# A change to a kernel

A Trainium2 kernel in raw Bass. Each change is traced through the code before it is run; then its result is given, and at the end why.

## The inputs

From the reference program:

~~~python
D_MODEL = 1024
BATCH = 1
SEQ = 512
DEPTH = 2
CHUNK = 64
N_META = 16
Q_BLOCK = 128
ROPE_THETA = 500000.0
NORM_EPS = 1e-6
POOL_WINDOWS = (2, 4, 8, 16)
POOL_GROUP = D_MODEL // 8
POOL_WIDTH = POOL_GROUP * len(POOL_WINDOWS)
DA_HEADS = 4
DA_DIM = 64
DA_VDIM = 2 * DA_DIM
DA_QK = DA_HEADS * 2 * DA_DIM
DA_WIDTH = DA_HEADS * DA_VDIM
DA_ROPE = DA_DIM // 4
DA_SUBLN_EPS = 1e-5
RW_HEAD = 64
RW_WIDTH = D_MODEL // 2
RW_HEADS = RW_WIDTH // RW_HEAD
RW_DECAY_LORA = 64
RW_A_LORA = 64
RW_GATE_LORA = 128
RW_SHIFT_WIDTH = 3 * RW_WIDTH + RW_DECAY_LORA + RW_A_LORA + RW_GATE_LORA
RW_SPLITS = (RW_WIDTH, 2 * RW_WIDTH, 3 * RW_WIDTH, 3 * RW_WIDTH + RW_DECAY_LORA,
             3 * RW_WIDTH + RW_DECAY_LORA + RW_A_LORA)
RW_GN_EPS = 64e-5
N_BRANCH = 3
BRANCH_WIDTH = 512
IN_PARTS = (POOL_WIDTH, DA_QK, DA_QK, DA_WIDTH, RW_SHIFT_WIDTH, N_BRANCH * D_MODEL)
IN_WIDTH = sum(IN_PARTS)
IN_SPLITS = tuple(int(s) for s in np.cumsum(IN_PARTS)[:-1])
D_FF = 2816
def setup_inputs(seed=0):
    out = dict(first_inputs(seed))
    for name, value in second_inputs(seed + 1).items():
        if name != "x":
            out[name + "_2"] = value
    return out
def setup_inputs(seed=0):
    import zlib
    import numpy as np
    out = dict(_drawn_inputs(seed))
    spreads = {}
    factors = {}
    for name, (base, spread) in spreads.items():
        noise = np.random.default_rng([zlib.crc32(name.encode()), seed]).standard_normal(out[name].shape)
        drawn = base * np.exp(spread * noise) if base else spread * noise
        out[name] = jnp.asarray(drawn.astype(out[name].dtype))
    for name, factor in factors.items():
        out[name] = (out[name] * factor).astype(out[name].dtype)
    return out
~~~

## The kernel

This version passes the check below. Parts that the changes do not touch are left out, as marked.

~~~python
import math
import numpy as np
import concourse.bass as bass
from concourse import mybir
from contextlib import ExitStack
F32 = mybir.dt.float32
F32R = mybir.dt.float32r
I32 = mybir.dt.int32
ALU = mybir.AluOpType
ACT = mybir.ActivationFunctionType
AX = mybir.AxisListType
MUL, ADD, SUB, MAX, MIN = ALU.mult, ALU.add, ALU.subtract, ALU.max, ALU.min
# ... lines 13 to 15 left out
FIRST = (0, 12)
ALPHA = 2.0 ** 0.25
BRANCHES = (1, 2, 0)
NFF = 22
NB = 23
MINB = 8
def col_plan():
    at, n = {}, 0
    def add(name, w):
        nonlocal n
        at[name] = n
        n += w
# ... lines 28 to 39 left out
    at, n = {}, 0
# ... lines 41 to 43 left out
        at[name] = (n, w)
# ... lines 45 to 47 left out
        at[name] = (m, w)
# ... lines 49 to 52 left out
    at, n = const_plan()
# ... lines 54 to 76 left out
    S = np.zeros((128, T), np.float32)
# ... lines 78 to 102 left out
    def __init__(self, sem, step=1):
        self.sem, self.step, self.n, self.at, self.known = sem, step, 0, {}, False
    def done(self, key):
        self.n += self.step
        assert self.at.setdefault(key, self.n) == self.n, key
        return self.sem, self.step
# ... lines 109 to 113 left out
    def wait_ge(self, sem, value):
        if self.seen.get(sem.name, 0) < value:
            self.seen[sem.name] = value
            self.e.wait_ge(sem, value)
# ... lines 118 to 132 left out
        self.s, self.at = signals, {}
# ... lines 134 to 136 left out
    def place(self, w, key, n=1, first=0):
        if not first <= self.next <= self.lim - n:
            self.next = first
        b = self.next
        self.next += n
        assert self.at.setdefault(key, b) == b, key
        self.await_empty(w, b, n)
        return b
# ... lines 145 to 152 left out
class Slabs:
# ... lines 154 to 157 left out
    def use(self, key, pieces, ended, split=True, lo="lo_dve"):
# ... lines 159 to 166 left out
    def before(self, i):
# ... lines 168 to 181 left out
    def c(self, name):
        o, w = self.cat[name]
        return self.K[:, o:o + w]
# ... lines 185 to 207 left out
def high_parts(k, e, w, upto):
    while k.hi_at < min(upto, len(k.slabs.rows)):
        i = k.hi_at
        k.hi_at += 1
        if k.slabs.rows[i][1]:
            n, hs = k.slabs.size(i), k.slabs.rows[i][4]
            w.wait_ge(*k.s[f"w{i % NRING}"][i])
            last = k.slabs.before(i)
# ... lines 216 to 228 left out
def mm(e, out, lhsT, rhs, start, stop):
    return e.matmul(out, lhsT, rhs, start=start, stop=stop, skip_group_check=True)
# ... lines 231 to 235 left out
    nk, ins = w[0].shape[1], None
# ... lines 237 to 241 left out
def project_two(k, e, w, slabs, rhs, made, at, n=T, cut=False):
    ins = [None, None]
# ... lines 244 to 247 left out
        ins[i] = mm3(e, k.PS[:, at[i] + hi, 0:ln], tuple(v[:, q, :] for v in k.views(slabs[i])[0]), rhs(q, a, ln),
                     q == 0, q == 7)
# ... lines 250 to 260 left out
def colsum(k, e, mat, src, b, n=T, first=True, last=True):
    ins = None
    for hi, (a, ln) in enumerate(HALVES[n]):
        ins = mm(e, k.PS[:, b + hi, 0:ln], mat, src[:, a:a + ln], first, last)
    return ins
def rms_pe(k, e, w, st, dst, n, summed=True):
# ... lines 267 to 278 left out
        k.both = True
def power_act(k, e, w, name, key, out, src, scale, eps, n=T):
# ... lines 281 to 283 left out
    e.activation(k.tv(out, n), src, ACT.Ln, scale=scale, bias=k.eps[eps]).then_inc(*s.done(key + ("log",)))
    w.wait_ge(*s[key + ("log",)])
    e.activation(out, out, ACT.Exp, scale=-0.5).then_inc(*s.done(key + ("rstd",)))
def square_act(k, e, w, st, src, dst, q, made=None):
# ... lines 288 to 295 left out
def rms_act(k, e, w, st, rs, n=T):
# ... lines 297 to 313 left out
def rms_dve(k, e, w, st, src, dst, rs, gname, l, low=None):
# ... lines 315 to 394 left out
def fill_act(k, e, w, l, at):
    s, f = k.s, k.fill[l]
    slabs, events = f.log[at]
    while k.fill_at["act"] < events:
# ... lines 399 to 419 left out
        else:
            w.wait_ge(*s["pool_pe"][l, i, "out", hi])
            w.wait_ge(*s["pool_dve"][l, i, "pooled"])
            e.activation(k.UU[i][:, 16 + a:16 + a + ln], k.PS[:, 6 + hi, 0:ln], ACT.Copy,
                         scale=k.col("pool_scale", i, l)).then_inc(*s["pool_act"].done((l, i, "out", hi)))
# ... lines 425 to 433 left out
        u, src, t = k.UU[g], k.UU[g], s["pool_act"][l, g, "in", 1]
# ... lines 435 to 450 left out
STEPS = [12, 4, 5, 6, 7, 0, 1, 2, 3, 8, 9, 10, 11, 13]
DECAY = -math.exp(-0.5)
def inputs_pe(k, e, w, l):
    s, banks = k.s, k.banks
    P, A, V = s["lin_pe"], s["lin_act"], s["lin_dve"]
# ... lines 456 to 475 left out
    slab = lambda i: k.slabs.use(("lin", l, i), [("w_in", (l,), 0, 8, (16 + STEPS[i]) * 128, 128)],
# ... lines 477 to 479 left out
    two = project_two(k, e, w, slabs, k.hx, lambda q: s["part_dve"][l, "h", q], two_at, cut=True)
# ... lines 481 to 495 left out
def inputs_act(k, e, w, l):
    s, at = k.s, k.banks.at
    P, A, V = s["lin_pe"], s["lin_act"], s["lin_dve"]
    for i in range(14):
# ... lines 500 to 525 left out
        if i == 2:
            high_parts(k, e, w, k.slabs.index["wa2", l] + AHEAD)
            for n in range(4):
                for part, (name, out) in enumerate((("rw_w0", k.LD), ("rw_a0", k.AA))):
                    w.wait_ge(*P[l, "lora", n, part])
                    e.activation(k.tv(out[:, n]), k.pv(at[l, "lora", n, part]), ACT.Sigmoid,
                                 bias=k.col(name, n, l)).then_inc(*A.done((l, "lora", n, part)))
            table_act(k, e)
    w.wait_ge(*V[l, "mixed", 13])
    k.both = False
    e.activation(k.GL, k.GL, ACT.Sigmoid).then_inc(*A.done((l, "gate")))
def inputs_dve(k, e, w, l):
    s, at = k.s, k.banks.at
    P, A, V = s["lin_pe"], s["lin_act"], s["lin_dve"]
# ... lines 540 to 624 left out
def along(k, e, j, b, left, right):
    ck, cw = chunks(j)
    two = right.shape[-1] == 128
# ... lines 628 to 634 left out
    s, banks = k.s, k.banks
    P, V, A = s["core_pe"], s["core_dve"], s["core_act"]
# ... lines 637 to 643 left out
        for kind, (src, by) in enumerate(((k.Vf, "core_act"), (k.BH, "core_act"), (k.Kf, "core_act"),
                                          (k.AH, "core_dve"))):
# ... lines 646 to 707 left out
        for i, src in enumerate((2, 1, 0) if j else ()):
# ... lines 709 to 767 left out
    s, at = k.s, k.banks.at
    P, V, A = s["core_pe"], s["core_dve"], s["core_act"]
# ... lines 770 to 805 left out
    s, at = k.s, k.banks.at
    P, V, A = s["core_pe"], s["core_dve"], s["core_act"]
# ... lines 808 to 925 left out
    s, at = k.s, k.banks.at
# ... lines 927 to 931 left out
        e.scalar_tensor_tensor(out=k.tv(k.T1[:, n]), in0=k.pv(at[l, "sum", n]), scalar=-1.0 / 64,
                               in1=k.tv(k.AH[:, n]), op0=MUL, op1=ADD).then_inc(*post.done((l, "centre", n)))
# ... lines 934 to 952 left out
def attention_pe(k, e, w, l, fill):
    s, banks = k.s, k.banks
    P, V, A = s["att_pe"], s["att_dve"], s["att_act"]
# ... lines 956 to 969 left out
    for half in range(2):
# ... lines 971 to 1012 left out
    def summed(u):
        j, h = UNITS[u]
        t0, n = TILES[j]
        w.wait_ge(*A[l, "at", u])
        w.wait_ge(*A[l, "v", 1, 3])
        w.wait_ge(*V[l, "v", 1, 4])
        for kt in range(j + 1):
            kn = TILES[kt][1]
            ins = mm(e, k.PS[:, 4, 0:n], k.VTa[0:kn, kt, h * 128:h * 128 + 128], k.AT[u % 2][0:kn, kt, 0:n],
                     kt == 0, kt == j)
        ins.then_inc(*P.done((l, "summed", u)))
        banks.emptied_by(4, 2, "att_act", (l, "bd", u))
# ... lines 1025 to 1040 left out
def attention_act(k, e, w, l, fill):
    s, at = k.s, k.banks.at
    P, V, A = s["att_pe"], s["att_dve"], s["att_act"]
# ... lines 1044 to 1050 left out
    for half in range(2):
# ... lines 1052 to 1064 left out
        ins = e.copy(k.AT[u % 2][0:16, 0, 0:n], k.PS[0:16, 5, 0:n])
# ... lines 1066 to 1068 left out
    def soft(u):
# ... lines 1070 to 1079 left out
        for c in range(2):
# ... lines 1081 to 1084 left out
            ins = e.activation(dst, src, ACT.Exp, bias=sc[0:n, 6 + c:7 + c], scale=0.125,
                               accum_out=sc[0:n, 8 + c:9 + c])
# ... lines 1087 to 1117 left out
    s, at = k.s, k.banks.at
    P, V, A, G = s["att_pe"], s["att_dve"], s["att_act"], s["att_pool"]
# ... lines 1120 to 1139 left out
    for half in range(2):
# ... lines 1141 to 1200 left out
    for n, src in ((2, k.Rf), (1, k.BD)):
# ... lines 1202 to 1237 left out
def merge_pe(k, e, w, l):
    s, banks = k.s, k.banks
# ... lines 1240 to 1250 left out
    slab = lambda m: k.slabs.use(("out", l, m), [("w_out", (l,), 0, 8, m * 128, 128)], ("out_pe", (l, m)))
    rhs = lambda q, a, ln: (k.MH[:, q, t0 + a:t0 + a + ln], k.MR[:, q, t0 + a:t0 + a + ln])
    first = [slab(0), slab(1)]
    at = [banks.place(w, ("out", l, m), 2) for m in range(2)]
    two = project_two(k, e, w, first, rhs, lambda q: s["part_dve"][l, "merged", q], at, T - t0)
# ... lines 1256 to 1290 left out
def merge_dve(k, e, w, l):
    s, at = k.s, k.banks.at
    own, n_own = slice(FIRST[l], T), T - FIRST[l]
# ... lines 1294 to 1337 left out
    s, banks = k.s, k.banks
# ... lines 1339 to 1345 left out
    s, at = k.s, k.banks.at
# ... lines 1347 to 1373 left out
def ffn_pe(k, e, w, l):
    s, banks = k.s, k.banks
    rms_pe(k, e, w, ("ffn", l), lambda q: k.H[:, q], T)
    beside, rest = ada_steps(l)
    slab = lambda f, p: k.slabs.use(("up", l, f, p), [("ffn_up", (l,), 0, 8, (22 * p + f) * 128, 128)],
# ... lines 1379 to 1381 left out
    for f in range(NFF):
        if beside[f] is not None:
            ada_slab(k, beside[f])
        if f == 0:
            slabs = [slab(0, p) for p in range(2)]
            at = [banks.place(w, ("up", l, 0, p), 2) for p in range(2)]
            two = project_two(k, e, w, slabs, rhs, lambda q: s["part_dve"][l, "f", q], at, T - t0, cut=True)
        for p in range(2):
            if f == 0:
                two[p].then_inc(*s["up_pe"].done((l, f, p)))
# ... lines 1392 to 1399 left out
    for m in range(8):
# ... lines 1401 to 1405 left out
        for k0, nk in ((0, 8), (8, 8), (16, 6)):
# ... lines 1407 to 1410 left out
            project(k, e, k.views(sl)[0], 0,
                    lambda q, a, ln: tuple(x[:, T - n + a:T - n + a + ln] for x in k.gated(k0 + q)), b, n, first=k0 == 0, last=k0 == 16).then_inc(*s["down_pe"].done((l, m, k0)))
        banks.emptied_by(b, len(HALVES[n]), "down_dve", (l, m))
def ffn_act(k, e, w, l):
    s, at = k.s, k.banks.at
    A = s["ffn_act"]
    own = slice(T - k.kept[l], T)
# ... lines 1418 to 1421 left out
        k.both = False
        e.activation(k.CD, k.colr("c_2", 0, 8), ACT.Silu).then_inc(*A.done("cond"))
    def silu(f):
        w.wait_ge(*s["ffn_dve"][l, "tap", f, 0, 0])
        k.both = False
        e.activation(k.CV[f % 2][0][:, own], k.CV[f % 2][0][:, own], ACT.Silu).then_inc(*A.done((l, "silu", f)))
    def part(f):
# ... lines 1429 to 1431 left out
        e.copy(k.gated(f)[0][:, own], k.HF[:, f, own]).then_inc(*s["part_act"].done((l, "hf", f)))
# ... lines 1433 to 1448 left out
    st, src, dst = next_norm(k, l)
# ... lines 1450 to 1459 left out
def ffn_dve(k, e, w, l):
    s, at = k.s, k.banks.at
    V = s["ffn_dve"]
    n = k.kept[l]
    own = slice(T - n, T)
# ... lines 1465 to 1471 left out
    beside, rest = ada_steps(l)
    def part(f):
        w.wait_ge(*s["part_act"][l, "hf", f])
        high, low = k.gated(f)
        e.tensor_tensor(low[:, own], k.HF[:, f, own], high[:, own].bitcast(F32), SUB).then_inc(*s["part_dve"].done((l, "hf", f)))
    for f in range(NFF):
# ... lines 1478 to 1480 left out
        for p in range(2):
# ... lines 1482 to 1487 left out
            e.tensor_scalar(cv[:, own], r[:, 530 - n:530], tap(2), None, MUL).then_inc(*V.done((l, "tap", f, p, 2)))
# ... lines 1489 to 1499 left out
    st, _, squares = next_norm(k, l)
# ... lines 1501 to 1511 left out
def ffn_pool(k, e, w, l):
# ... lines 1513 to 1515 left out
    for f in range(NFF):
        w.wait_ge(*s["ffn_act"][l, "silu", f])
        w.wait_ge(*s["ffn_dve"][l, "tap", f, 1, 0])
        own = slice(T - k.kept[l], T)
        e.tensor_tensor(k.HF[:, f, own], k.CV[f % 2][0][:, own], k.CV[f % 2][1][:, own], MUL).then_inc(*s["ffn_pool"].done((l, f)))
def zero_results(k, e, w):
# ... lines 1522 to 1526 left out
    for i in range(MINB, NB):
        e.dma_start(k.ys[128 * i:128 * i + 128, :], zt).then_inc(*s["zero_results"].done("all" if i == NB - 1 else i))
def ln_pe(k, e, w, st, src, tmp, nt, made, first=0):
    s, banks = k.s, k.banks
    b = banks.place(w, (st, "sum"), 1, first)
    for q in range(nt):
        w.wait_ge(*made(q))
        ins = colsum(k, e, k.c("one"), src(q), b, 512, q == 0, q == nt - 1)
    ins.then_inc(*s["ln_pe"].done((st, "sum")))
    banks.emptied_by(b, 1, "ln_dve", (st, "centre", nt - 1))
    b = banks.place(w, (st, "var"), 1, first)
    for q in range(nt):
        w.wait_ge(*s["ln_act"][st, "square", q])
        colsum(k, e, k.c("one"), tmp(q % 2), b, 512, q == 0, q == nt - 1).then_inc(*s["ln_pe"].done((st, q)))
    banks.emptied_by(b, 1, "ln_act", (st, "log"))
def ln_act(k, e, w, st, dst, tmp, rs, nt, width, scale, shift, func=ACT.Identity, after=None):
    s = k.s
    table_act(k, e)
    for q in range(nt):
        if q >= 2:
            w.wait_ge(*s["ln_pe"][st, q - 2])
        w.wait_ge(*s["ln_dve"][st, "centre", q])
        e.activation(tmp(q % 2), dst(q), ACT.Square).then_inc(*s["ln_act"].done((st, "square", q)))
    w.wait_ge(*s["ln_pe"][st, nt - 1])
    power_act(k, e, w, "ln_act", (st,), rs, k.PS[:, k.banks.at[st, "var"], 0:512], 1.0 / width, 1e-5, 512)
    k.both = k.both and func is ACT.Identity
    for q in range(nt):
        w.wait_ge(*s["ln_dve"][st, "scaled", q])
        e.activation(dst(q), dst(q), func, scale=scale(q), bias=shift(q)).then_inc(*s["ln_act"].done((st, q)))
# ... lines 1556 to 1559 left out
def ln_dve(k, e, w, st, src, dst, rs, nt, width, after=None):
    s, at = k.s, k.banks.at
    V = s["ln_dve"]
    w.wait_ge(*s["ln_pe"][st, "sum"])
    for q in range(nt):
        e.scalar_tensor_tensor(out=dst(q), in0=k.PS[:, at[st, "sum"], 0:512], scalar=-1.0 / width, in1=src(q), op0=MUL,
                               op1=ADD).then_inc(*V.done((st, "centre", q)))
    w.wait_ge(*s["ln_act"][st, "rstd"])
    w.wait_ge(*V[st, "centre", nt - 1])
    for q in range(nt):
        e.tensor_tensor(dst(q), dst(q), rs, MUL).then_inc(*V.done((st, "scaled", q)))
        if after and q >= 2:
            after(q - 2)
# ... lines 1573 to 1583 stand in the diff
        *A.done((st, "log", i)))
    w.wait_ge(*A[st, "log", i])
    e.activation(k.stat(st, "dev", i), k.stat(st, "dev", i), ACT.Exp, scale=-0.5).then_inc(*A.done((st, "rstd", i)))
def mean_dve(k, e, w, st, i, parts, made):
    V = k.s["ln_dve"]
    a = [k.stat(st, x, i) for x in parts]
    w.wait_ge(*made)
    if len(a) == 2:
        e.tensor_tensor(a[0], a[0], a[1], ADD).then_inc(*V.done((st, "sum", i)))
        w.wait_ge(*V[st, "sum", i])
    e.tensor_scalar(k.stat(st, "mean", i), a[0], -1.0 / 1024, None, MUL).then_inc(*V.done((st, "mean", i)))
def rows_dve(k, e, w, st, i, src, tmp, dst, gain, shift, total=None):
    V = k.s["ln_dve"]
    w.wait_ge(*V[st, "mean", i])
    if i:
        w.wait_ge(*V[st, "out", i - 1])
    e.scalar_tensor_tensor(out=tmp, in0=src, scalar=k.stat(st, "mean", i), in1=gain, op0=ADD, op1=MUL).then_inc(
        *V.done((st, "centre", i)))
    w.wait_ge(*k.s["ln_act"][st, "rstd", i])
    w.wait_ge(*V[st, "centre", i])
    e.scalar_tensor_tensor(out=dst, in0=tmp, scalar=k.stat(st, "dev", i), in1=shift, op0=MUL, op1=ADD,
                           accum_out=total).then_inc(*V.done((st, "out", i)))
ORDER = [16, 20, 17, 21, 18, 22, 19, 23, 4, 5, 6, 7, 0, 1, 2, 3, 12, 13, 14, 15, 8, 9, 10, 11]
# ... lines 1607 to 1610 left out
def mixer_pe(k, e, w):
    s, banks = k.s, k.banks
# ... lines 1613 to 1615 left out
    e.transpose(k.PS[0:48, b, 0:128], k.MOD, k.c("id")).then_inc(*s["row_pe"].done("mod"))
    banks.emptied_by(b, 1, "row_dve", "mod")
    slab = lambda m: k.slabs.use(("in2", m), [("w_in_2", (0,), 0, 8, m * 128, 128)], ("in2_pe", m))
    rhs = lambda q, a, n: (k.UHm[:, q, a:a + n], k.URm[:, q, a:a + n])
    slabs = [slab(m) for m in ORDER[0:2]]
    two_at = [banks.place(w, ("in2", m)) for m in ORDER[0:2]]
    two = dict(zip(ORDER, project_two(k, e, w, slabs, rhs, lambda q: s["part_dve"]["u", q], two_at, 512)))
    for m in ORDER:
        if m in two:
            two[m].then_inc(*s["in2_pe"].done(m))
        else:
            sl = slab(m)
# ... lines 1628 to 1631 left out
    P, V, A = s["hgrn_pe"], s["hgrn_dve"], s["hgrn_act"]
    chunk = lambda c: slice(128 * c, 128 * c + 128)
    for h in range(4):
# ... lines 1635 to 1637 left out
        for c in range(4):
            ins = mm(e, k.PS[:, 4 + h, chunk(c)], k.KF[:, h, chunk(c)], k.QF[:, h, chunk(c)], True, True)
# ... lines 1640 to 1658 left out
    def gather(lev):
# ... lines 1660 to 1665 left out
        ins.then_inc(*P.done(("gather", lev)))
    scores(0)
    w.wait_ge(*A["VT", 3])
    for h in range(4):
# ... lines 1670 to 1672 left out
        ins.then_inc(*P.done(("gather", 7, h)))
# ... lines 1674 to 1701 left out
    banks.next = 4
    for h in range(4):
        b = banks.place(w, ("norm", h), 1, 4)
        w.wait_ge(*A["square", h])
        mm(e, k.PS[:, b, 0:512], k.c("one"), k.SQ[:, h], True, True).then_inc(*P.done(("norm", h)))
# ... lines 1707 to 1711 left out
def out2_pe(k, e, w):
    s, banks = k.s, k.banks
# ... lines 1714 to 1723 left out
    def slab(half, x):
# ... lines 1725 to 1732 left out
    for x in range(4):
# ... lines 1734 to 1744 left out
        if x < 3:
            ins.then_inc(*s["out2_pe"].done(("slab", x)))
# ... lines 1747 to 1755 left out
def mixer_act(k, e, w):
    s, at = k.s, k.banks.at
    A, V, P = s["hgrn_act"], s["hgrn_dve"], s["hgrn_pe"]
    def high_u(q):
        w.wait_ge(*s["ln_act"]["mod1", q])
# ... lines 1761 to 1768 left out
    for m in ORDER:
        high_parts(k, e, w, k.slabs.index["in2", m] + AHEAD)
        q, kind = m % 4, m // 4
        src, bias = k.PS[:, at["in2", m], 0:512], k.col("b_in_2", m)
        w.wait_ge(*s["in2_pe"][m])
        k.both = k.both and kind in (2, 4)
# ... lines 1775 to 1792 left out
    B = k.Bm
    e.activation(k.DEm, B[:, :, 127::128], ACT.Exp).then_inc(*A.done("decay"))
    for h in range(4):
        for c in range(3):
            ins = e.activation(k.KE[:, h, 128 * c:128 * c + 128], B[:, h, 128 * c:128 * c + 128], ACT.Exp, scale=-1.0,
                               bias=B[:, h, 128 * c + 127:128 * c + 128])
# ... lines 1799 to 1803 left out
    w.wait_ge(*P["gather", 7, 1])
    w.wait_ge(*P["scores", 0])
    e.activation(k.WW2[0], k.PS[:, 4:6, :].rearrange("p a t -> p (a t)"), ACT.Copy, scale=k.c("hm")[:, 0:1]).then_inc(
# ... lines 1807 to 1814 left out
    w.wait_ge(*P["gather", 6])
    w.wait_ge(*P["out", 3])
    for h in range(4):
        e.activation(k.SQ[:, h], k.PS[:, h, 0:512], ACT.Square).then_inc(*A.done(("square", h)))
# ... lines 1819 to 1821 left out
    def high(q):
        if q < 4:
            w.wait_ge(*V["out", q])
        else:
            w.wait_ge(*s["ln_act"]["conv", q - 4])
# ... lines 1827 to 1839 left out
    k.both = False
# ... lines 1841 to 1864 left out
def mixer_dve(k, e, w):
    s, at = k.s, k.banks.at
    A, V, P, C = s["hgrn_act"], s["hgrn_dve"], s["hgrn_pe"], s["conv_dve"]
# ... lines 1868 to 1886 left out
    taps, ready, last = [0] * 4, 0, 0
    def conv(n):
        nonlocal last
        for _ in range(n):
# ... lines 1891 to 1903 left out
            last = q
# ... lines 1905 to 2019 left out
    def own(i):
# ... lines 2021 to 2044 left out
    O = s["out2_dve"]
    def add(half, i):
        cols = slice(512 * half, 512 * half + 512)
        t, z = k.half[i % 2], k.z[i][:, cols]
        w.wait_ge(*s["out2_pe"]["z", half, i])
        if half or i >= 2:
            w.wait_ge(*(O["z", half, i - 2] if i >= 2 else O["z", 0, 2 + i]))
        e.tensor_tensor(t, k.PS[:, 4 * half + i, :], k.row["g1"][:, cols], MUL).then_inc(*O.done(("z", half, i, "scaled")))
        w.wait_ge(*O["z", half, i, "scaled"])
        w.wait_ge(*s["row_dve"]["x", i])
        e.scalar_tensor_tensor(out=z, in0=t, scalar=1.0, in1=z, op0=MUL, op1=ADD,
                               accum_out=k.stat("ln1", ("first", "second")[half], i)).then_inc(*O.done(("z", half, i)))
# ... lines 2057 to 2116 left out
    s, banks = k.s, k.banks
# ... lines 2118 to 2140 left out
        ins = mm(e, k.PS[:, 5, 16 * i + 16:80].rearrange("p (t e) -> p t e", e=16), k.c("one"),
                 sel[:, i].unsqueeze(1).broadcast_to([128, 4 - i, 16]), False, i == 3)
# ... lines 2143 to 2147 left out
        ins = mm(e, k.PS[:, 6, 0:2 * NB], k.place[:, c], k.what[:, c], c == 0, c == 7)
# ... lines 2149 to 2153 left out
    k.both = False
    e.activation(q1(k.R[0]), k.PS[:, 4, 0:64], ACT.Sigmoid).then_inc(*s["route_act"].done("sigmoid"))
def routing_dve(k, e, w):
# ... lines 2157 to 2159 left out
    four, diag, tril, group, token, starts, places, names = [
# ... lines 2161 to 2163 left out
    own = lambda x: q2(x).unsqueeze(3).broadcast_to([128, 16, 4, 4])
# ... lines 2165 to 2173 left out
    e.tensor_tensor(pair, own(sb), other(sb), ADD).then_inc(*t)
    e.tensor_tensor(more, other(sb), own(sb), ALU.is_gt).then_inc(*step.on())
    e.tensor_tensor(same, other(sb), own(sb), ALU.is_equal).then_inc(*step.on())
# ... lines 2177 to 2199 left out
    e.tensor_tensor_scan(q1(cs), token, q1(sel), 0.0, MUL, ADD).then_inc(*step.on())
# ... lines 2201 to 2214 left out
    blocks, ci, first = k.r16[3:6]
# ... lines 2216 to 2219 left out
    e.tensor_reduce(blocks, k.over4, AX.X, ADD).then_inc(*t)
    t = step.after()
    e.tensor_tensor_scan(ci, k.c("one")[:, 0:16], blocks, 0.0, MUL, ADD).then_inc(*t)
    t = step.after()
    e.tensor_tensor(first, ci, blocks, SUB).then_inc(*t)
# ... lines 2225 to 2237 left out
    e.tensor_tensor(k.past, wide(k.SL, NB + 1), starts.unsqueeze(1).broadcast_to([128, 8, NB + 1]), ALU.is_ge).then_inc(*t)
    t = step.after()
    e.tensor_reduce(k.nth, k.past, AX.X, ADD).then_inc(*t)
    e.tensor_tensor(k.within, k.past[:, :, 0:NB], k.past[:, :, 1:NB + 1], SUB).then_inc(*step.on())
    t = step.after()
    e.scalar_tensor_tensor(out=k.nth, in0=k.nth, scalar=-128.0, in1=k.SL, op0=MUL, op1=ADD).then_inc(*t)
    e.tensor_tensor(k.what[:, :, 0:NB], k.within, wide(names, NB), MUL).then_inc(*step.on())
    e.tensor_tensor(k.what[:, :, NB:2 * NB], k.within, wide(k.CS, NB), MUL).then_inc(*step.on())
# ... lines 2246 to 2253 left out
    e.tensor_tensor(k.cmp3, ci.unsqueeze(1).broadcast_to([128, NB, 16]),
                    k.c("bi").unsqueeze(2).broadcast_to([128, NB, 16]), ALU.is_le).then_inc(*t)
# ... lines 2256 to 2262 left out
    e.tensor_copy(k.tok, k.PS[:, 6, 0:NB]).then_inc(*D.done("tokens"))
    e.tensor_copy(k.nblk, ci[:, 15:16]).then_inc(*D.done("count"))
    e.tensor_copy(k.WS, k.PS[:, 6, NB:2 * NB]).then_inc(*D.done("weights"))
# ... lines 2266 to 2270 left out
def expert_high(k, e, w, *which):
    for g in which:
        if g < 12 * NB:
            raw, _, high = expert_slab(k, g)
            w.wait_ge(*k.s[f"expert{g % NRAW}"][g])
            if g >= 12:
                w.wait_ge(*k.s["moe_pe"]["slab", g - 12])
            e.copy(high, raw).then_inc(*k.s["moe_act"].done(("high", g)))
def expert_low(k, e, w, *which):
    for g in which:
        if g < 12 * NB:
            raw, low, high = expert_slab(k, g)
            w.wait_ge(*k.s["moe_act"]["high", g])
            e.tensor_tensor(low, raw, high.bitcast(F32), SUB).then_inc(*k.s["moe_dve"].done(("low", g)))
def turn_pe(k, e, w, bk):
    for part in range(2):
# ... lines 2287 to 2291 left out
        ins.then_inc(*k.s["moe_pe"].done((bk, "rows", part)))
        k.banks.emptied_by(b, 1, "moe_dve", (bk, "rows", part))
def rows_of(k, bk, part):
    src = k.PS[:, k.banks.at["block rows", bk, part], :].rearrange("p (k t) -> p k t", k=4)
    return src, [x[:, 4 * part:4 * part + 4, :] for x in k.UB[bk % 2]]
def turn_act(k, e, w, bk):
    for part in range(2):
        src, (high, low) = rows_of(k, bk, part)
        if bk >= 2:
            w.wait_ge(*k.s["moe_pe"]["slab", 12 * (bk - 2) + 7])
        w.wait_ge(*k.s["moe_pe"][bk, "rows", part])
        e.copy(high, src).then_inc(*k.s["moe_act"].done((bk, "rows", part)))
def turn_dve(k, e, w, bk):
    for part in range(2):
        src, (high, low) = rows_of(k, bk, part)
        w.wait_ge(*k.s["moe_act"][bk, "rows", part])
        e.tensor_tensor(low, src, high.bitcast(F32), SUB).then_inc(*k.s["moe_dve"].done((bk, "rows", part)))
def block_pe(k, e, w, bk):
    s, banks = k.s, k.banks
    P, V = s["moe_pe"], s["moe_dve"]
    x = k.UB[bk % 2]
    g = 12 * bk
    def slab(i):
# ... lines 2315 to 2320 left out
    for i in range(4):
# ... lines 2322 to 2324 left out
        ins.then_inc(*P.done(("slab", g + i)))
# ... lines 2326 to 2346 left out
    def down(q):
# ... lines 2348 to 2350 left out
        w.wait_ge(*s["moe_act"][bk, "turned", q // 2])
        w.wait_ge(*s[f"expert{(g + 8 + q) % NRAW}"][g + 8 + q])
        wd = expert_slab(k, g + 8 + q)[0]
        for half in range(2):
            ins = mm(e, k.PS[:, banks.at["down2", bk] + half, :], k.HT2[:, q, :], wd[:, 512 * half:512 * half + 512],
                     q == 0, q == 3)
        ins.then_inc(*P.done(("slab", g + 8 + q)))
    for i in range(4):
        ins = up(0, i)
    ins.then_inc(*P.done((bk, "first half")))
    for i in range(4):
        up(1, i).then_inc(*P.done(("slab", g + 4 + i)))
# ... lines 2363 to 2368 left out
def block_act(k, e, w, bk):
    s, at = k.s, k.banks.at
    P, V, A = s["moe_pe"], s["moe_dve"], s["moe_act"]
    g = 12 * bk
    def turned(half):
        if bk:
            w.wait_ge(*P["slab", g - 1])
# ... lines 2376 to 2382 left out
    w.wait_ge(*P["slab", g + 3])
    k.both = False
    e.activation(k.SI, k.PS[:, at["gate", bk], :], ACT.Silu).then_inc(*A.done((bk, "silu")))
    if bk + 1 < NB:
# ... lines 2387 to 2393 left out
    e.dma_start(k.ys[128 * bk:128 * bk + 128, :], k.YB[bk % 2]).then_inc(*s[f"result{bk % 2}"].done(bk))
def block_dve(k, e, w, bk):
    s, at = k.s, k.banks.at
    P, V, A = s["moe_pe"], s["moe_dve"], s["moe_act"]
    g = 12 * bk
    def product(half):
        cols = slice(256 * half, 256 * half + 256)
# ... lines 2401 to 2403 left out
        w.wait_ge(*(P["slab", g + 7] if half else P[bk, "first half"]))
        e.tensor_tensor(k.HB[:, cols], k.PS[:, at["up2", bk, half], 0:256], k.SI[:, cols], MUL).then_inc(
            *V.done((bk, "product", half)))
    expert_low(k, e, w, g + 6, g + 7)
    if bk + 1 < NB:
# ... lines 2409 to 2411 left out
    expert_low(k, e, w, g + 13)
    product(1)
    expert_low(k, e, w, g + 14, g + 15, g + 16, g + 17)
    if bk >= 2:
# ... lines 2416 to 2422 stand in the diff
    if bk:
        w.wait_ge(*k.s["moe_pe"][bk - 1, "rows", 1])
    e.indirect_dma_start(k.GG, None, k.ug, bass.IndirectOffsetOnAxis(ap=k.tok[:, bk:bk + 1], axis=0)).then_inc(
        *k.s["rows"].done(bk))
def block_pool(k, e, w, bk):
    if bk + 1 < NB:
        fetch_rows(k, e, w, bk + 1)
def fetch_slabs(k, e, w, bk, which):
    s = k.s
    at = e.value_load(k.eb[0:1, bk:bk + 1], min_val=0, max_val=15)
    for i in which:
        g = 12 * bk + i
        if g >= NRAW:
            w.wait_ge(*s["moe_pe"]["slab", g - NRAW])
        src = k.wmoe[i // 4, bass.ds(at, 1)].rearrange("a p n -> (a p) n")
        e.dma_start(expert_slab(k, g)[0], src[:, 1024 * (i % 4):1024 * (i % 4) + 1024]).then_inc(
            *s[f"expert{g % NRAW}"].done(g))
def fetch_sp(k, e, w, bk):
# ... lines 2441 to 2465 stand in the diff
    fetch_slabs(k, e, w, 0, range(LEAD))
    w.wait_ge(*s["route_dve"]["count"])
    used = e.value_load(k.nblk[0:1, 0:1], min_val=MINB, max_val=NB)
    for bk in range(NB):
        if bk < MINB:
            fetch_sp(k, e, w, bk)
            continue
        names = [f"expert{g % NRAW}" for g in range(12 * bk + LEAD, min(12 * bk + LEAD + 12, 12 * NB))]
        sent = [(name, s[name].n) for name in names]
        with e.If(used > bk):
            fetch_sp(k, e, Awaits(e), bk)
        with e.Else():
# ... lines 2478 to 2492 stand in the diff
                *V.done((i, "first")))
            w.wait_ge(*V[i, "first"])
# ... lines 2495 to 2506 stand in the diff
    for i in range(4):
        for n in range(2):
            c = 4 * n + i
            e.indirect_dma_start(k.GB[i][n], None, k.ys,
                                 bass.IndirectOffsetOnAxis(ap=k.idx[:, c:c + 1], axis=0)).then_inc(
                *s[f"gather{i}"].done(i if n else (i, "first")))
def follow(step, k, e, w, l):
    at = 0
# ... lines 2515 to 2519 left out
def program_pe(k, e):
    w, s = Awaits(e), k.s
    w.wait_ge(*s["one"]["all"])
    for l in range(2):
# ... lines 2524 to 2532 left out
        rms_pe(k, e, w, ("mix", l), lambda q: k.H[:, q], T, summed=l == 1)
        inputs_pe(k, e, w, l)
        w.wait_ge(*s["load"]["cst"])
        k.banks.lim = 6
# ... lines 2537 to 2540 left out
        k.banks.lim = 8
        merge_pe(k, e, w, l)
        ffn_pe(k, e, w, l)
    rms_pe(k, e, w, "final", lambda q: k.XX[:, q], 512)
    mixer_pe(k, e, w)
# ... lines 2546 to 2551 stand in the diff
        k.fill_at["act"] = 0
        fill = follow(fill_act, k, e, w, l)
        layer_act(k, e, w, l)
# ... lines 2555 to 2562 left out
        merge_act(k, e, w, l)
        ffn_act(k, e, w, l)
    rms_act(k, e, w, "final", k.rs[:, 0:512], 512)
    mixer_act(k, e, w)
# ... lines 2567 to 2573 stand in the diff
    for value, x in k.eps.items():
        e.memset(x, value).then_inc(*s["consts"].done(value))
    for l in range(2):
        k.fill_at["dve"] = 0
# ... lines 2578 to 2597 left out
    blocks(k, e, w, "moe_dve", block_dve)
    combine_dve(k, e, w)
def program_pool(k, e):
# ... lines 2601 to 2619 left out
    blocks(k, e, w, None, block_pool)
    combine_pool(k, e, w)
def program_sp(k, e):
    w, s = Awaits(e), k.s
    e.dma_start(k.K[:, 0:384], k.cst[:, 0:384]).then_inc(*s["one"].done("all"))
    for i in range(4):
        c = slice(2 * T * i, 2 * T * i + 2 * T)
        e.dma_start(k.Xf[:, c], k.xin[:, c]).then_inc(*s[f"x{i}"].done("all"))
    off, nk = 0, const_plan()[1]
    for i, row in enumerate(k.slabs.rows):
# ... lines 2630 to 2633 left out
        if i == k.slabs.index["in2", ORDER[0]] + 2:
            o = k.cat["hrs"][0]
            w.wait_ge(*s["rms_dve"]["final", "scaled", 7])
            e.dma_start(k.K[:, o:o + 1088 + NB], k.cst2).then_inc(*s["load"].done("cst2"))
# ... lines 2638 to 2643 left out
            e.dma_start(k.ring[:, i % NRING, 0:n], src).then_inc(*s[f"w{i % NRING}"].done(i))
        else:
            s[f"w{i % NRING}"].done(i)
        off += 128 * n
# ... lines 2648 to 2656 stand in the diff
           "post_dve", "att_pe", "att_act", "att_dve", "att_pool", "merge_pe", "merge_dve", "merge_pool", "out_pe",
# ... lines 2658 to 2664 stand in the diff
             *(f"expert{i}" for i in range(NRAW)), "w0", "w1", "w2", "w3", "w4")
def memory(nc, ctx, k):
    k.cat, nk = const_plan()
    k.cols_at, ncol = col_plan()
# ... lines 2669 to 2675 left out
    k.tok = ctx.enter_context(nc.sbuf_tensor("TOKI", [128, NB], I32))[:, :]
    k.eb = ctx.enter_context(nc.sbuf_tensor("EBI", [128, NB], I32))[:, :]
    k.PS = ctx.enter_context(nc.psum_tensor("PS", [128, 8, 512], F32))[:, :, :]
# ... lines 2679 to 2681 left out
    at = lambda name, kind, a, n: nc.alloc_sbuf_tensor_at(name, [128, n], kind, offset=base + 4 * a)[:, :]
# ... lines 2683 to 2687 left out
    ring, A = at("RING", F32, rg, nb), at("ARENA", F32, ar, 29600)
    ringR, highR = at("RINGR", F32R, rg, NRING * SLAB), at("HIGHR", F32R, rg + NRING * SLAB, NHIGH * SLAB)
    parts = {name: at(name, F32R, ar + a, n) for name, (a, n) in ARENA_R.items()}
# ... lines 2691 to 2762 left out
    k.z, k.whole, k.junk = wide(6144, 4), wide(11264, 2), A[:, 15360:16384]
    k.half = [A[:, 10240 + 512 * i:10752 + 512 * i] for i in range(2)]
    k.uT = [tiles(A[:, 13312 + 1024 * i:14336 + 1024 * i]) for i in range(2)]
    k.x1, k.u = [[x[:, 1024 * i:1024 * i + 1024] for i in range(4)] for x in (k.Xf, k.Hf)]
    k.row = dict(zip(("g1", "b_out", "ln1_g", "ln1_b", "sc2", "sh2"), wide(18552, 6)))
    k.row.update(zip(("g2", "ln2_g", "ln2_b"), k.u))
    parts_of = ("first", "second", "sum", "mean", "var", "dev")
    k.stat = lambda st, name, i: k.small[:, 64 + 24 * ("ln1", "mod2", "ln2").index(st) + 6 * i + parts_of.index(name):][:, 0:1]
# ... lines 2771 to 2776 left out
    k.CS, k.SL, k.nth, k.WS = buf(8), buf(8), buf(8), buf(NB)
    k.past, k.within = tiles(buf(8 * NB + 8)), tiles(buf(8 * NB))
    k.what, k.place = tiles(buf(16 * NB)), tiles(buf(1024))
    k.cmp3, k.ebf = tiles(buf(NB * 16), NB), buf(NB)
    assert o <= 5000
    k.WL, k.WR = tiles(A[:, 5000:5000 + 1024 * NRAW], NRAW), tiles(parts["WR"], NRAW + 8)
    k.GB = [(k.WL[:, 2 * i], k.WL[:, 2 * i + 1]) for i in range(4)]
    k.YB = [ring[:, 5120 + 1024 * i:6144 + 1024 * i] for i in range(2)]
    k.GG = ring[:, 0:1024]
# ... lines 2786 to 2791 stand in the diff
    k.ug, k.ys = dram("ug", [512, 1024]), dram("ys", [NB * 128, 1024])
    k.modrow = dram("modrow", [48, 128])
def start_over(k):
# ... lines 2795 to 2798 left out
    k.fill, k.fill_at, k.both = {}, {}, False
    k.hi_at, k.lo_at, k.gate_open = 0, {"lo_dve": 0, "lo_pool": 0}, False
def build(nc, xin, cols, cst, cst2, wmoe, rows, outp):
    ctx = ExitStack()
    with ctx:
        k = Kernel()
        k.xin, k.cols, k.cst, k.cst2, k.wmoe, k.rowsin, k.outp, k.wts = xin, cols, cst, cst2, wmoe, rows, outp, None
# ... lines 2806 to 2808 left out
        k.slabs, k.banks = Slabs(), Banks(k.s)
# ... lines 2810 to 2818 left out
        for run, engine in zip(programs, (block.tensor, block.scalar, block.vector, block.gpsimd, block.sync)):
            engine(lambda e, run=run: run(k, e))
    return [row[0] for row in k.slabs.rows]
def pack_cols(inp):
    at, n = col_plan()
# ... lines 2824 to 2873 left out
def kernel(**inputs):
# ... lines 2875 to 2881 left out
    dr = lambda name, shape, kind: nc.dram_tensor(name, shape, F32, kind=kind).ap()
# ... lines 2883 to 2888 left out
    outp = dr("outp", (512, 1024), "ExternalOutput")
# ... lines 2890 to 2894 left out
~~~

## The check

Each version is built for the chip and then run in the instruction-level simulator with its race detector on. The run must end, and the outputs must be finite and agree with the reference within bounds. A version can fail by a data race, a semaphore race, a deadlock, NaN or inf, wrong values, a read of memory that it has not written, or a refusal by the build. The simulator fills memory that was never written with NaN and refuses most reads of bytes that still belong to an earlier tile.

## Change 1, to the kernel above

~~~diff
--- before.py
+++ after.py
@@ -1573,11 +1573,11 @@
     if after:
         for q in range(nt - 2, nt):
             after(q)
-def rows_act(k, e, w, st, i, src):
+def rows_act(k, e, w, st, i, src, junk=None, means=None):
     A = k.s["ln_act"]
     table_act(k, e)
-    w.wait_ge(*k.s["ln_dve"][st, "mean", i])
-    e.activation(k.junk, src, ACT.Square, bias=k.stat(st, "mean", i), accum_out=k.stat(st, "var", i)).then_inc(
+    w.wait_ge(*(means or k.s["ln_dve"])[st, "mean", i])
+    e.activation(junk or k.junk, src, ACT.Square, bias=k.stat(st, "mean", i), accum_out=k.stat(st, "var", i)).then_inc(
         *A.done((st, "square", i)))
     w.wait_ge(*A[st, "square", i])
     e.activation(k.stat(st, "dev", i), k.stat(st, "var", i), ACT.Ln, scale=1.0 / 1024, bias=k.eps[1e-5]).then_inc(
@@ -2416,7 +2416,6 @@
         w.wait_ge(*s[f"result{bk % 2}"][bk - 2])
     w.wait_ge(*s["row_c"]["ln2_b"])
     w.wait_ge(*P["slab", g + 11])
-    two = lambda x: x.rearrange("p (a t) -> p a t", a=2)
     e.scalar_tensor_tensor(out=two(k.YB[bk % 2]), in0=k.PS[:, at["down2", bk]:at["down2", bk] + 2, :],
                            scalar=k.WS[:, bk:bk + 1], in1=two(k.row["g2"]), op0=MUL, op1=MUL).then_inc(*V.done((bk, "out")))
 def fetch_rows(k, e, w, bk):
@@ -2441,25 +2440,29 @@
     fetch_slabs(k, e, w, bk, range(LEAD, 12))
     if bk + 1 < NB:
         fetch_slabs(k, e, w, bk + 1, range(LEAD))
-def blocks(k, e, w, own, body, transfers=lambda bk: ()):
+def blocks(k, e, w, own, body, transfers=()):
     s = k.s
     w.wait_ge(*s["route_dve"]["count"])
     used = e.value_load(k.nblk[0:1, 0:1], min_val=MINB, max_val=NB)
-    for bk in range(NB):
-        if bk < MINB:
-            body(k, e, w, bk)
-            continue
+    for bk in range(MINB):
+        body(k, e, w, bk)
+    def rest(bk):
         before = s[own].n if own else 0
-        sent = [(name, s[name].n) for name in transfers(bk)]
+        sent = {name: s[name].n for name in transfers}
         with e.If(used > bk):
             body(k, e, Awaits(e), bk)
+            if bk + 1 < NB:
+                rest(bk + 1)
         with e.Else():
+            for name, n in sent.items():
+                e.wait_ge(s[name].sem, n)
+                for x in range(n, s[name].n, 16):
+                    e.sem_inc(s[name].sem, 16)
             if own and s[own].n > before:
                 e.wait_ge(s[own].sem, before)
-                e.sem_inc(s[own].sem, s[own].n - before)
-            for name, n in sent:
-                e.wait_ge(s[name].sem, n)
-                e.sem_inc(s[name].sem, 16)
+                for x in range(before, s[own].n, 16):
+                    e.sem_inc(s[own].sem, min(16, s[own].n - x))
+    rest(MINB)
 def blocks_sp(k, e, w):
     s = k.s
     w.wait_ge(*s["route_dve"]["experts"])
@@ -2478,15 +2481,42 @@
             for name, n in sent:
                 e.wait_ge(s[name].sem, n)
                 e.sem_inc(s[name].sem, 16)
+def two(x):
+    return x.rearrange("p (a t) -> p a t", a=2)
+def combine_pe(k, e, w):
+    s = k.s
+    def add(i, mat, x, first=False, last=False):
+        for half in range(2):
+            ins = mm(e, k.PS[:, k.banks.at["token sum", i] + half, :], mat, x[:, 512 * half:512 * half + 512], first, last)
+        return ins
+    w.wait_ge(*s["sum_dve"]["unit"])
+    for i in (1, 3):
+        k.banks.place(w, ("token sum", i), 2)
+        add(i, k.unit, k.x1[i], first=True)
+    for i in (1, 3):
+        w.wait_ge(*s[f"gather{i}"][i])
+        add(i, k.c("id"), k.GB[i][0])
+        add(i, k.c("id"), k.GB[i][1], last=True).then_inc(*s["sum_pe"].done(i))
+def token_sum(k, i):
+    b = k.banks.at["token sum", i] if i % 2 else 0
+    return k.PS[:, b:b + 2, :] if i % 2 else two(k.GB[i][1])
 def combine_act(k, e, w):
+    A = k.s["ln_act"]
     for i in range(4):
-        rows_act(k, e, w, "ln2", i, k.GB[i][1])
+        if i % 2:
+            w.wait_ge(*k.s["sum_pe"][i])
+            e.activation(two(k.junk), token_sum(k, i), ACT.Identity, scale=-1.0 / 1024,
+                         accum_out=k.stat("ln2", "mean", i)).then_inc(*A.done(("ln2", "mean", i)))
+            w.wait_ge(*A["ln2", "mean", i])
+        rows_act(k, e, w, "ln2", i, token_sum(k, i), two(k.junk), A if i % 2 else k.s["ln_dve"])
 def combine_dve(k, e, w):
     s = k.s
     V = s["sum_dve"]
+    w.wait_ge(*s["moe_dve"][NB - 1, "out"])
+    e.tensor_scalar(k.unit, k.c("id"), ALPHA, None, MUL).then_inc(*V.done("unit"))
     w.wait_ge(*s["row_c"]["ln2_b"])
-    for i in range(5):
-        if i < 4:
+    def summed(i):
+        if i % 2 == 0:
             ga, gb = k.GB[i]
             w.wait_ge(*s[f"gather{i}"][i])
             e.scalar_tensor_tensor(out=ga, in0=k.x1[i], scalar=ALPHA, in1=ga, op0=MUL, op1=ADD).then_inc(
@@ -2495,12 +2525,24 @@
             e.scalar_tensor_tensor(out=gb, in0=gb, scalar=1.0, in1=ga, op0=MUL, op1=ADD,
                                    accum_out=k.stat("ln2", "first", i)).then_inc(*V.done(i))
             mean_dve(k, e, w, "ln2", i, ("first",), V[i])
-        if i:
-            ga, gb = k.GB[i - 1]
-            rows_dve(k, e, w, "ln2", i - 1, gb, ga, ga, k.row["ln2_g"], k.row["ln2_b"])
+    def normed(i):
+        out = k.GB[i][0]
+        w.wait_ge(*(s["ln_act"] if i % 2 else s["ln_dve"])["ln2", "mean", i])
+        e.scalar_tensor_tensor(out=two(out), in0=token_sum(k, i), scalar=k.stat("ln2", "mean", i), in1=two(k.row["ln2_g"]),
+                               op0=ADD, op1=MUL).then_inc(*s["ln_dve"].done(("ln2", "centre", i)))
+        w.wait_ge(*s["ln_act"]["ln2", "rstd", i])
+        w.wait_ge(*s["ln_dve"]["ln2", "centre", i])
+        for c in (slice(0, 512), slice(512, 1024)) if i == 3 else (slice(0, 1024),):
+            e.scalar_tensor_tensor(out=out[:, c], in0=out[:, c], scalar=k.stat("ln2", "dev", i), in1=k.row["ln2_b"][:, c],
+                                   op0=MUL, op1=ADD).then_inc(*s["ln_dve"].done(("ln2", "out", i, c.start)))
+    summed(0)
+    normed(0)
+    summed(2)
+    normed(1)
+    normed(2)
+    normed(3)
 def combine_pool(k, e, w):
     s = k.s
-    w.wait_ge(*s["moe_pe"]["slab", 12 * NB - 1])
     for i in range(2):
         w.wait_ge(*s[f"result{i}"][NB - 2 + (NB - i) % 2])
     w.wait_ge(*s["moe_dve"][NB - 1, "out"])
@@ -2546,6 +2588,7 @@
     routing_pe(k, e, w)
     turn_pe(k, e, w, 0)
     blocks(k, e, w, "moe_pe", block_pe)
+    combine_pe(k, e, w)
 def program_act(k, e):
     w, s = Awaits(e), k.s
     for l in range(2):
@@ -2567,7 +2610,7 @@
     routing_act(k, e, w)
     expert_high(k, e, w, *range(LEAD))
     turn_act(k, e, w, 0)
-    blocks(k, e, w, "moe_act", block_act, lambda bk: (f"result{bk % 2}",))
+    blocks(k, e, w, "moe_act", block_act, ("result0", "result1"))
     combine_act(k, e, w)
 def program_dve(k, e):
     w, s = Awaits(e), k.s
@@ -2648,9 +2691,10 @@
     k.weights = off
     blocks_sp(k, e, w)
     for i in range(4):
-        w.wait_ge(*s["ln_dve"]["ln2", "out", i])
-        e.dma_start(k.outp[128 * i:128 * i + 128, :], k.GB[i][0]).then_inc(*s["out"].done(i))
-    w.wait_ge(*s["out"][3])
+        for c in (slice(0, 512), slice(512, 1024)) if i == 3 else (slice(0, 1024),):
+            w.wait_ge(*s["ln_dve"]["ln2", "out", i, c.start])
+            e.dma_start(k.outp[128 * i:128 * i + 128, c], k.GB[i][0][:, c]).then_inc(*s["out"].done((i, c.start)))
+    w.wait_ge(*s["out"][3, 512])
 SIGNALS = ("consts", "rms_pe", "rms_act", "rms_dve", "part_act", "part_dve", "hi", "lo_dve", "lo_pool", "gate_pe", "gate_act",
            "pool_pe", "pool_act", "pool_dve", "zero_pool", "lin_pe", "lin_act", "lin_dve",
            "core_pe", "core_act", "core_dve", "core_pool", "post_pe", "post_act",
@@ -2658,7 +2702,7 @@
            "out_dve", "up_pe", "down_pe", "down_dve", "ffn_act", "ffn_dve", "ffn_pool", "ada_pe", "ada_dve", "ln_pe",
            "ln_act", "ln_dve", "in2_pe", "in2_act", "in2_dve", "conv_dve", "hgrn_pe", "hgrn_act", "hgrn_dve",
            "row_pe", "row_dve", "out2_pe", "out2_dve", "route_pe", "route_act", "route_dve", "moe_pe", "moe_act",
-           "moe_dve", "sum_dve")
+           "moe_dve", "sum_dve", "sum_pe")
 TRANSFERS = ("load", "one", "cols", "x0", "x1", "x2", "x3", "gate_out0", "gate_out1", "regate0", "regate1", "regate2", "zero_results", "kept",
              "reload", "row_mod", "row_a", "row_b", "row_c", "u_out", "gather0", "gather1", "gather2", "gather3",
              "rows", "result0", "result1", "out",
@@ -2786,6 +2830,7 @@
     UBR = at("UBR", F32R, rg + 1024, 4096)
     k.UB = [[tiles(UBR[:, 2048 * i + 1024 * x:2048 * i + 1024 * x + 1024]) for x in range(2)] for i in range(2)]
     k.HB, k.SI = ring[:, 7168:7680], ring[:, 8704:9216]
+    k.unit = k.SI[:, 0:128]
     k.HT2 = tiles(ring[:, 7680:8192], 4)
     dram = lambda name, shape: nc.dram_tensor(name, shape, F32).ap()
     k.gates, k.xkeep = dram("gates", [48, 128, T]), dram("xkeep", [128, 8 * T])
~~~

### Trace

1. The hunks, in order.
- `rows_act`: new parameters `junk` and `means`; the Square's output becomes `junk or k.junk`, the mean wait becomes `(means or k.s["ln_dve"])`.
- `block_dve`: the local `two` lambda goes; a module-level `two` replaces it.
- `blocks`: the trips `bk >= MINB` become nested `If`s through `rest`; each `Else` makes up all remaining counts in steps of 16.
- `combine_pe`, `token_sum` (new): tokens 1 and 3 are summed on TensorE into two PSUM banks each; signals `sum_pe`, `sum_dve["unit"]`.
- `combine_act`: an Identity with `accum_out` writes the mean for odd i; `rows_act` gets `two(k.junk)`.
- `combine_dve`: writes `k.unit`; order `summed(0)`, `normed(0)`, `summed(2)`, `normed(1..3)`; row 3 is split into halves.
- `combine_pool`: the wait on `moe_pe["slab", 275]` goes.
- `program_pe` calls `combine_pe`; `program_act` passes `("result0", "result1")`.
- `program_sp`: five output DMAs, final wait on `out[3, 512]`.
- `SIGNALS` gains `sum_pe`; `memory` adds `k.unit = k.SI[:, 0:128]`.

2. `junk or k.junk`. With the default `None` the expression yields `k.junk`. From `combine_act` it receives `two(k.junk)`, an access pattern of shape [128, 2, 512], so Python takes its truth value. Does an access pattern permit that? The class is not printed and the Trainium skill does not say. The same holds for `means or ...` on the signal class, whose lines 109 to 113 are left out; the printed part defines `__init__` and `done`. Shapes agree: `src` is [128, 2, 512] for odd and even i alike.

3. `blocks`, counts. `rest(8)` records `before` and `sent`, traces body 8, then `rest(9)` up to `rest(22)`. When the `Else` of trip bk is traced, `s[own].n` already holds the count after block 22. For `used = 8`, the `Else` of 8 lifts `moe_act` from its count after block 7 to the final count; `min(16, n - x)` makes the pieces add up exactly. Results: after block 7, `result0` = 64 (blocks 0, 2, 4, 6) and `result1` = 64. The final values are 12 × 16 = 192 and 11 × 16 = 176, plus nothing else in the printed lines; the loop adds 8 and 7 increments of 16. For `used = 22`: the `Else` of 22 has `result0` at 176 going to 192, and `result1` with an empty range. For `used = 23` no `Else` runs. The totals match on every path. Whether the builder accepts 15 nested `If`s is not shown.

4. Can a made-up count satisfy a wait before the real data? Each `sem_inc` follows `e.wait_ge(s[name].sem, n)` or `e.wait_ge(s[own].sem, before)`, so all real increments have arrived first. Intermediate values 16 apart are met only by waits for skipped keys. `blocks_sp` keeps per-trip `If`s; in skipped trips its `Else` waits on expert semaphores only. In the taken trip bk, `fetch_slabs` for bk + 1 waits on `moe_pe["slab", g - NRAW]`, which TensorE supplies in a body. No cycle appears.

5. `combine_pool` without the `moe_pe` wait. The gathers write `k.GB`, which is `k.WL` slots 0 to 7, read by `down(q)` as `wd`. Is the last read still ordered before the gathers? `w.wait_ge(*s["moe_dve"][NB - 1, "out"])` stays. The last real `out` follows `w.wait_ge(*P["slab", g + 11])`, and the `Else` increments follow it. Prefetched slabs of block `used` (`range(LEAD)`) also land in `k.WL`: `expert_low(k, e, w, g + 13)` and `g + 14 .. g + 17` precede `out` on VectorE and wait on the matching `high`, which waits on the DMA. `LEAD` and the handling of g + 12 are left out. The printed waits close the visible part.

6. `k.unit` inside `k.SI`. ScalarE writes `SI` in `silu`; VectorE reads it in `product`. The write of `unit` follows `w.wait_ge(*s["moe_dve"][NB - 1, "out"])`, which covers every `product` completion on that semaphore; the wait on `silu` stands in the omitted lines of `product`. TensorE reads `unit` after `sum_dve["unit"]`. That line orders it.

7. `combine_pe` banks. `place` is called twice with n = 2 and `lim = 8`: two disjoint pairs, each after `await_empty`, whose body is left out. The `unit` wait also puts these writes after the last VectorE read of `down2`. Per bank: one `start=True` matmul of 512 columns, then two accumulations, giving `ALPHA·x1 + GB0 + GB1`. No other group opens in those banks. Operands are fp32 SBUF [128, 128] and [128, 512]; each output fills one bank. `gather{i}[i]` is 32, both DMAs in full. `sum_pe` rides on the last matmul; the Trainium skill, TensorE: Matmul & The Clock Gate, states that matmuls complete in program order.

8. Two engines reading one bank. For i = 1, ScalarE reads the pair in the Identity, signals `ln_act["ln2", "mean", 1]`, waits on it, and issues the Square with `src = token_sum(k, 1)`. VectorE in `normed(1)`:
`w.wait_ge(*(s["ln_act"] if i % 2 else s["ln_dve"])["ln2", "mean", i])`
then the `centre` instruction with `in0=token_sum(k, i)`. The wait on `rstd` comes only after `centre`. Is anything else placing `centre` after `square`? Before it VectorE has waited on `rstd` 0 and its own keys; `square` 1 comes later on `ln_act`. Is `square` after `centre`? ScalarE waits only on its own mean. Both instructions are released by the same increment and read the same two banks on all 128 partitions. The Trainium skill, PSUM — Partial Sum Buffer, states that two engines on one bank and quadrant at once raise a collision, reads against reads included, even at disjoint columns. For i = 3 the same pair exists: VectorE has waited on `rstd` 2, then mean 3, and `square` 3 is unordered with `centre` 3. This is an unordered PSUM bank access in the program on every path.

9. `k.junk` writes on ScalarE. Identity 1 follows the waits on `square` 0; Square 1 follows the wait on mean 1. The chain holds through i = 3. The mean is the accumulated sum of `-x/1024`, the sign that `bias` and `op0=ADD` expect.

10. Deadlock check. ScalarE i = 0 needs `ln_dve` mean 0 from `summed(0)`; i = 1 needs `sum_pe` 1; i = 2 needs mean 2, issued before `normed(1)`; `normed(0)` needs only `rstd` 0. No cycle. For even i, `out = GB[i][0]` was last read by the `gb` instruction, waited on in `mean_dve`; for odd i its TensorE reads precede `sum_pe`, hence the mean.

11. Output. Five DMAs raise `out` to 80; each waits on its own `ln_dve` key, and the halves of row 3 are disjoint columns. The final wait takes the full 80.

12. Weighing. The truth test of step 2 and the nesting depth of step 3 could stop the build, but neither rests on a printed line. The fault that the printed lines show is step 8: ScalarE's Square and VectorE's `centre` read the same PSUM banks with no order, for i = 1 and i = 3, whatever `used` is. The forecast is a PSUM bank conflict at `normed(1)`.

Verdict before the run: it fails with a data race (chance of passing: 22 in 100).

### Result

The version failed with a data race.

~~~text
PsumBankConflict: PSUM bank conflict (core 0): DVE READ(PS) and the earlier Activation READ(PS) both use PSUM bank 3, partitions 0-31, and nothing orders them: the earlier instruction is Activation instruction #1731 and engine DVE is only synchronized with Activation instructions through #1730.
Prior Instruction I-27309 : ACT Activation wait:S[s_ln_act]>=56 out=[dt.float32@ARENA_54_set+15360:[[29600, 128], [1, 1024]], dt.float32@SMALL_set+122:[[700, 128], [1, 1]]] in=[dt.float32@PS_set+1536:[[4096, 128], [1, 1024]], dt.float32@SMALL_set+121:[[700, 128], [1, 1]], 1, 0] func=ActivationFunctionType.Square  update:S[s_ln_act]++1
Current Instruction I-32911 : DVE TensorScalarPtr wait:S[s_ln_act]>=56 out=[dt.float32@ARENA_54_set+7048:[[29600, 128], [1, 1024]]] in=[dt.float32@PS_set+1536:[[4096, 128], [1, 1024]], dt.float32@SMALL_set+121:[[700, 128], [1, 1]], dt.float32@H_50_set+1024:[[4224, 128], [1, 1024]]] op0=AluOpType.add reverse0=False op1=AluOpType.mult reverse1=False apply_transpose=False is_tensor_scalar_addr=False is_scalar_tensor_tensor=True is_tensor_tensor_scan=False negate_second_output=False  update:S[s_ln_dve]++1
~~~

## Trying a fix

Step 8 found it: Activation #1731 is `Square` 1, I-32911 is `centre` 1; both wait for `s_ln_act` 56 and read `PS` from offset 1536, bank 3. The VectorE wait must cover the square. One wait on the `square` key serves tokens 1 and 3 and covers the mean.

~~~diff
--- before.py
+++ after.py
@@ -2528,5 +2528,5 @@
     def normed(i):
         out = k.GB[i][0]
-        w.wait_ge(*(s["ln_act"] if i % 2 else s["ln_dve"])["ln2", "mean", i])
+        w.wait_ge(*(s["ln_act"]["ln2", "square", i] if i % 2 else s["ln_dve"]["ln2", "mean", i]))
         e.scalar_tensor_tensor(out=two(out), in0=token_sum(k, i), scalar=k.stat("ln2", "mean", i), in1=two(k.row["ln2_g"]),
                                op0=ADD, op1=MUL).then_inc(*s["ln_dve"].done(("ln2", "centre", i)))
~~~

For odd tokens `centre` now starts after `Square` has completed, so the two reads of each bank pair are ordered; the `ln_act` count also covers the mean. No signal count or memory range changes. `Square` needs nothing from `centre`, so no cycle arises. The remaining risk is a second fault in the late part that the stopped run hid: token 3, the split output row or the final values. A pass is likely. Chance of passing: 90 in 100.

The patched version passed the check.

The run confirms that one wait on the `square` key, for tokens 1 and 3 alike, removes the unordered pair and that no later fault fails the check; the patched version was not run on a chip. The patch cures the fault: the two PSUM reads now come one after the other. It gives up only the overlap of Square and `centre` for odd tokens; the TensorE sum stays. Even tokens keep their wait on the VectorE mean.

## Why change 1 failed

The rule comes from the Trainium skill, PSUM — Partial Sum Buffer: two engines must not use one bank and quadrant at once, reads against reads included. Before the change both instructions read `k.GB[i][1]` in SBUF, where the rule does not apply.

A chip would be harmed when the reads overlap: the same page reports error 1004 and mostly wrong data for colliding readers (not run here).

The trace in hindsight. Step 8 decided it, and the run bore it out for i = 1. The same pair for i = 3 is not reported, since the message names one conflict; the patch orders it too. The result settles the doubts of steps 2 and 3: `junk or k.junk`, `means or ...` and the 15 nested `If`s all built. Step 5 rested partly on left-out lines (`LEAD`, slab g + 12); the patched version also lacks the `moe_pe` wait, and the check raises nothing there. Step 6 leaned on a left-out wait and step 7 on the body of `await_empty`; the lines they judged pass unchanged.

To carry over. When a change moves an operand that ScalarE and VectorE both read from SBUF into PSUM, list every access to each bank and quadrant, reads and writes, and check that semaphore waits order each pair from two engines, since two reads of one bank and quadrant also collide.
